# A change to a kernel

A Trainium2 kernel in Tile. Each change is traced through the code before it is run; then its result is given, and at the end why.

## The inputs

From the reference program:

~~~python
D_MODEL = 1024
BATCH = 1
SEQ = 128
DEPTH = 2
DEC_BATCH = 1
DEC_SEQ = 256
PAST_LEN = 128
GRID_W = 64
CHUNK = 128
N_GROUPS_A = 4
D_A = D_MODEL
N_HEADS = 8
HEAD_DIM = D_MODEL // (2 * N_HEADS)
V_DIM = 2 * HEAD_DIM
ATTN_W = N_HEADS * V_DIM
D_FF = ((8 * D_MODEL // 3 + 127) // 128) * 128
IN_W = 2 * D_A + 3 * ATTN_W + 2 * D_MODEL
N_MOD = 9
ROPE_THETA = 10000.0
Q_BLOCK = 128
EPS = 1e-6
kernel_name = 'hybrid_dit_gmlp_diffattn_step'
_first_inputs = setup_inputs
_narrow_inputs = setup_inputs
~~~

The reference program's inputs, by name, type and shape:

~~~text
x_prompt: float32 [1, 128, 1024]
x_sample: float32 [1, 256, 1024]
cache_k: float32 [1, 2, 128, 8, 128]
cache_v: float32 [1, 2, 128, 8, 128]
c: float32 [1, 1024]
c_ctx: float32 [1024]
w_mod: float32 [2, 1024, 9216]
b_mod: float32 [2, 9216]
g_norm: float32 [2, 3, 1024]
ffn1_w13: float32 [2, 1024, 5632]
ffn1_w2: float32 [2, 2816, 1024]
w_in: float32 [2, 1024, 7168]
sgu_gain: float32 [2, 1024]
w_spatial: float32 [2, 4, 128, 128]
b_spatial: float32 [2, 4, 128]
lam: float32 [2, 4, 64]
subln_gain: float32 [2, 128]
w_branch_a: float32 [2, 1024, 1024]
w_branch_b: float32 [2, 1024, 1024]
w_out: float32 [2, 1024, 1024]
ffn2_w13: float32 [2, 1024, 5632]
ffn2_w2: float32 [2, 2816, 1024]
g_final: float32 [1024]
~~~

## The kernel

This version passes the check below. Parts that the changes do not touch are left out, as marked.

~~~python
import math
from contextlib import ExitStack
import concourse.bass as bass
import concourse.tile as tile
from concourse import mybir
from concourse.masks import make_identity
from concourse._compat import with_exitstack
F32 = mybir.dt.float32
F32R = mybir.dt.float32r
AF = mybir.ActivationFunctionType
ALU = mybir.AluOpType
AX = mybir.AxisListType
P = 128
D = 1024
KD = 8
NT = 384
NU = NT + 2
DEPTH = 2
NFF = 22
NH = 8
GRID_W = 64
EPS = 1e-6
SWAP16 = [(i + 16) % 32 for i in range(32)]
RAW_BUFS = 7
PER_HEAD = 27
LO_LAG = 4
ORDER = [(c[0], int(c[1:])) for c in "S0 F1 B0 T1 F3 E0 C0 O2 F4 P1 F1 X2".split()]
W_BUFS = 4
TINY = {"yq": 2, "yv": 2, "ys": 2, "yl": 2, "yb": 3, "y2": 4, "yo": 4, "ye": 4, "yc": 4}
SH1, SC1, GT1, SH2, SC2, GT2, SH3, SC3, GT3 = range(9)
TOK = ((1, 0, 256), (0, 256, 384))
CTXS = slice(256, 384)
LATS = slice(0, 256)
@with_exitstack
def hybrid_step(
    ctx: ExitStack,
    tc: tile.TileContext,
    a: dict,
):
    nc = tc.nc
    T, V, S, G = nc.tensor, nc.vector, nc.scalar, nc.gpsimd
    cp = ctx.enter_context(tc.tile_pool(name="cp", bufs=1))
    sp = ctx.enter_context(tc.tile_pool(name="sp", bufs=1))
    pp = ctx.enter_context(tc.tile_pool(name="pp", bufs=1, space=bass.MemoryType.PSUM))
    def ps_mm():
        return pp.tile([P, 512], F32, tag="mm", name="mm", bufs=4)
    def tmp(w=NT):
        return sp.tile([P, w], F32, tag="t", name="t", bufs=5)
    def tiny(w, tag="y"):
        return sp.tile([P, w], F32, tag=tag, name=tag, bufs=TINY.get(tag, 6))
    ident = cp.tile([P, P], F32, name="ident")
    ones = cp.tile([P, P], F32, name="ones")
    epst = cp.tile([P, 1], F32, name="epst")
    nhalf = cp.tile([P, 4], F32, name="nhalf")
    cos_t = cp.tile([P, 256], F32, name="cos_t")
    sin_t = cp.tile([P, 256], F32, name="sin_t")
    cond = cp.tile([P, KD, 2], F32, name="cond")
    scond = cp.tile([P, KD, 32], F32, name="scond")
    bmod = cp.tile([P, DEPTH, 9, KD], F32, name="bmod")
    gnorm = cp.tile([P, DEPTH, 3, KD], F32, name="gnorm")
    sgain = cp.tile([P, DEPTH, KD], F32, name="sgain")
    sublng = cp.tile([P, DEPTH], F32, name="sublng")
    gfin = cp.tile([P, KD], F32, name="gfin")
    neglam = cp.tile([P, DEPTH], F32, name="neglam")
    modT = cp.tile([P, DEPTH, 9, KD, 2], F32, name="modT")
    amod = cp.tile([P, 3, KD, 2], F32, name="amod")
    x = cp.tile([P, KD, NT], F32, name="x")
    tiled = cp.tile([P, P], F32, name="tiled")
    def slot(i, shape, dt=F32):
        return sp.tile(shape, dt, tag=f"S{i}", name=f"S{i}")
    def duo(p):
        return tuple(slot(2 * p + n, [P, KD, NT], F32R) for n in range(2))
    role = {"X": 3, "Y": 0, "Z": 1, "W": 2}
    jobs = []
    chunks = []
    events = []
    class Job:
        def __init__(self, keys, gen, mods=(), pre=None):
            self.first = len(chunks)
            chunks.extend(keys)
            self.n = len(keys)
            self.gen = gen
            self.mods = mods
            jobs.append(self)
    raw_of = {}
    split_of = {}
    st = {"loaded": 0, "done": 0, "split": 0, "job": 0, "cur": None}
    order = []
    gone = set()
    def plan_order():
        seen = set()
        upto = 0
        def see(key):
            if key not in seen:
                seen.add(key)
                order.append(key)
        for j in jobs:
            for m in j.mods:
                see(m)
            if j.n:
                lim = min(len(chunks), j.first + max(j.n, 1) + W_BUFS - 1)
                if j.n > W_BUFS:
                    lim = min(len(chunks), j.first + W_BUFS)
                while upto < lim:
                    see(chunks[upto])
                    upto += 1
                while upto < min(len(chunks), j.first + j.n + W_BUFS - 1):
                    see(chunks[upto])
                    upto += 1
    def dram_of(key):
        ap = a[key[0]]
        for i in key[1:-1]:
            ap = ap[i]
        return ap[:, key[-1] * 1024:(key[-1] + 1) * 1024]
    def load_next(upto=RAW_BUFS):
        while st["loaded"] < len(order) and st["loaded"] < st["done"] + upto:
            key = order[st["loaded"]]
            t = sp.tile([P, 1024], F32, tag="raw", name="raw", bufs=RAW_BUFS)
            nc.sync.dma_start(out=t, in_=dram_of(key))
            raw_of[key] = t
            st["loaded"] += 1
    def raw_done(key):
        del raw_of[key]
        gone.add(key)
        while st["done"] < st["loaded"] and order[st["done"]] in gone:
            st["done"] += 1
        load_next()
    later = []
    def defer(fn, n):
        later.append([n, fn])
    def run_later(n=1):
        for e in later:
            e[0] -= n
        while later and later[0][0] <= 0:
            later.pop(0)[1]()
    def split_upto(c):
        c = min(c, len(chunks) - 1)
        while st["split"] <= c:
            i = st["split"]
            key = chunks[i]
            raw = raw_of[key]
            hi = sp.tile([P, 1024], F32R, tag="whi", name="whi", bufs=W_BUFS)
            lo = sp.tile([P, 1024], F32R, tag="wlo", name="wlo", bufs=W_BUFS)
            S.activation(out=hi, in_=raw, func=AF.Copy)
            def low(hi=hi, lo=lo, raw=raw, key=key):
                V.tensor_tensor(out=lo, in0=raw, in1=hi.bitcast(F32), op=ALU.subtract)
                raw_done(key)
            defer(low, LO_LAG)
            split_of[i] = (hi, lo)
            st["split"] += 1
    def w_get(c):
        if c >= st["split"] - 1:
            split_upto(c)
            run_later(99)
        split_upto(c + W_BUFS - 1)
        return split_of.pop(c)
    bg = []
    def run_bg(n=1):
        for _ in range(n):
            if bg:
                bg.pop(0)()
# ... lines 162 to 177 left out
    def fill(n):
        for _ in range(n):
            if not step():
                return
    def run_until(job_index):
        while st["job"] < job_index or (st["job"] == job_index and st["cur"] is not None):
            if not step():
                return
    def mm3(ps, w_hi, w_lo, r_hi, r_lo, first, last):
        T.matmul(ps, lhsT=w_hi, rhs=r_hi, start=first, stop=False)
        T.matmul(ps, lhsT=w_lo, rhs=r_hi, start=False, stop=False)
        T.matmul(ps, lhsT=w_hi, rhs=r_lo, start=False, stop=last)
    def col_job(key, rhs, evac, n=NT, beside=()):
        def gen(c):
            hi, lo = w_get(c)
            ps = ps_mm()
            r_hi, r_lo = rhs()
            for kt in range(KD):
                sl = slice(kt * P, (kt + 1) * P)
                mm3(ps[:, :n], hi[:, sl], lo[:, sl], r_hi[:, kt, :], r_lo[:, kt, :], kt == 0, kt == KD - 1)
                for at, f in beside:
                    if at == kt:
                        f()
                yield
            evac(ps[:, :n])
        Job([key], gen)
    def lead_group(keys, evacs, l, i):
        def gen(c):
            n = len(keys)
            split_upto(c + n)
            run_later(99)
            ws = [split_of.pop(c + e) for e in range(n)]
            pss = [ps_mm() for _ in range(n)]
            r_hi, r_lo = rhs_u()
            seq = [(e, kt) for kt in range(5) for e in range(n)]
            seq += [(e, kt) for e in range(n) for kt in range(5, KD)]
            for at, (e, kt) in enumerate(seq):
                if at == 6:
                    norm_stats()
                if at == 14:
                    norm_bcast()
                sl = slice(kt * P, (kt + 1) * P)
                hi, lo = ws[e]
                mm3(pss[e][:, :NU], hi[:, sl], lo[:, sl], r_hi[:, kt, :], r_lo[:, kt, :], kt == 0, kt == KD - 1)
                if kt == KD - 1:
                    evacs[e](pss[e][:, :NU])
                    split_upto(c + n + 1 + e)
                yield
        Job(keys, gen)
    def lead(keys, evacs, l, i, pc_sh):
        lead_group(keys[:3], evacs[:3], l, i)
        make = make_h(l, i, pc_sh)
        n = len(keys) - 3
        at = [divmod(e * (KD * n - 6) // KD + 2, KD) for e in range(KD)]
        for e in range(n):
            beside = [(kt, lambda k=k: make(k)) for k, (j, kt) in enumerate(at) if j == e]
            col_job(keys[3 + e], rhs_u, evacs[3 + e], NU, beside)
    def start_group(keys, rhs, evacs, make):
        q_keys = [[("w_mod0", n, q, e) for n in range(2) for e in range(2)] for q in range(4)]
        late = {}
        def products(q):
            big = pp.tile([P, 2, 512], F32, tag="sc", name="sc")
            ms = []
            for n in range(2):
                raws = [raw_of[k] for k in q_keys[q][2 * n:2 * n + 2]]
                ps = big[:, 0, n * 256:(n + 1) * 256]
                for kk in range(2):
                    for g in range(4):
                        kt = 2 * g + kk
                        T.matmul(
                            ps[32 * g:32 * g + 32, :], lhsT=scond[:, kt, :], rhs=raws[kt // 4][:, kt % 4 * 256:(kt % 4 + 1) * 256],
                            start=kk == 0, stop=kk == 1, tile_position=(0, 32 * g))
                if q == 3:
                    for k in q_keys[q][2 * n:2 * n + 2]:
                        raw_done(k)
            for n in range(2):
                t = tmp(256)
                S.activation(out=t, in_=big[:, 0, n * 256:(n + 1) * 256], func=AF.Copy)
                ms.append(t)
            late[q] = (big, ms)
        def finish(q):
            big, ms = late.pop(q)
            dts = slice(2 * q, 2 * q + 2)
            for n, pc in enumerate((SC1, SH1)):
                for f in range(2):
                    T.transpose(
                        out=big[:, 1, n * 256 + f * P:n * 256 + (f + 1) * P], in_=ms[n][:, f * P:(f + 1) * P],
                        identity=ident)
                t = tiny(4, "yq").rearrange("p (f n) -> p f n", f=2)
                V.tensor_reduce(
                    out=t, in_=big[:, 1, n * 256:(n + 1) * 256].rearrange("p (f g x) -> p f x g", f=2, g=4)[:, :, 0:2, :],
                    op=ALU.add, axis=AX.X)
                V.tensor_tensor(
                    out=modT[:, 0, pc, dts, :], in0=t,
                    in1=bmod[:, 0, pc, dts].unsqueeze(2).to_broadcast([P, 2, 2]), op=ALU.add)
                if n == 0:
                    V.scalar_tensor_tensor(
                        out=amod[:, 0, dts, :], in0=modT[:, 0, pc, dts, :], scalar=1.0,
                        in1=gnorm[:, 0, 0, dts].unsqueeze(2).to_broadcast([P, 2, 2]), op0=ALU.add, op1=ALU.mult)
        def gen(c):
            n = len(keys)
            nst["h"] = duo(role["Y"])
            norm_stats()
            split_upto(c + 1)
            products(0)
            norm_bcast()
            run_later(99)
            finish(0)
            make(0)
            make(1)
            split_upto(c + n - 1)
            run_later(99)
            ws = [split_of.pop(c + i) for i in range(n)]
            pss = [ps_mm() for _ in range(n)]
            r_hi, r_lo = rhs()
            for q in range(4):
                seq = [(i, kt) for kt in (2 * q, 2 * q + 1) for i in range(n)]
                if q == 3:
                    seq = [(i, kt) for i in range(n) for kt in (6, 7)]
                for e, (i, kt) in enumerate(seq):
                    if q < 3 and e == 1:
                        products(q + 1)
                    if q < 3 and e == 3:
                        finish(q + 1)
                        make(2 * q + 2)
                        make(2 * q + 3)
                    sl = slice(kt * P, (kt + 1) * P)
                    hi, lo = ws[i]
                    mm3(pss[i][:, :NT], hi[:, sl], lo[:, sl], r_hi[:, kt, :], r_lo[:, kt, :], kt == 0, kt == KD - 1)
                    if kt == KD - 1:
                        evacs[i](pss[i][:, :NT])
                        if i == 0:
                            split_upto(c + n)
                    yield
        Job(keys, gen, mods=keys + q_keys[3])
    def tokmajor_job(keys, lhs, evac, mods=None):
        state = {}
        def mk(i):
            def gen(c):
                hi, lo = w_get(c)
                if i == 0:
                    state["ps"] = [ps_mm() for _ in range(3)]
                l_hi, l_lo = lhs()
                for k2 in range(2):
                    kt = 2 * i + k2
                    sl = slice(k2 * 512, (k2 + 1) * 512)
                    for j in range(3):
                        ts_ = slice(j * P, (j + 1) * P)
                        ps = state["ps"][j]
                        first, last = kt == 0, kt == KD - 1
                        T.matmul(ps, lhsT=l_hi[:, kt, ts_], rhs=hi[:, sl], start=first, stop=False)
                        T.matmul(ps, lhsT=l_hi[:, kt, ts_], rhs=lo[:, sl], start=False, stop=False)
                        T.matmul(ps, lhsT=l_lo[:, kt, ts_], rhs=hi[:, sl], start=False, stop=last)
                        if j == 0:
                            yield
                        elif j == 1:
                            yield
                        else:
                            yield
                            yield
                if i == 3:
                    for j in range(3):
                        evac(j, state["ps"][j])
            return gen
        for i in range(4):
            Job([keys[i]], mk(i))
            if mods:
                mods.put()
    def split_act(dst_hi, dst_lo, src, lag=1):
        S.activation(out=dst_hi, in_=src, func=AF.Copy)
        def low():
            V.tensor_tensor(out=dst_lo, in0=src, in1=dst_hi.bitcast(F32), op=ALU.subtract)
        if lag:
            defer(low, lag)
        else:
            low()
    def mod_finish(l, pc):
        if pc in (SC1, SC2, SC3):
            i = pc // 3
            V.scalar_tensor_tensor(
                out=amod[:, i], in0=modT[:, l, pc], scalar=1.0,
                in1=gnorm[:, l, i, :].unsqueeze(2).to_broadcast([P, KD, 2]), op0=ALU.add, op1=ALU.mult)
        elif pc in (GT1, GT2, GT3):
            V.tensor_scalar(out=modT[:, l, pc], in0=modT[:, l, pc], scalar1=0.5, scalar2=None, op0=ALU.mult)
    def mod_piece(l, pc):
        acc = [sp.tile([P, 1024], F32, tag="KA", name="acc", bufs=2) for _ in range(2)]
        for kt in range(KD):
            key = ("w_mod", l, pc, kt // 2, kt % 2)
            raw = raw_of[key]
            for n in range(2):
                s = scond[:, kt, n:n + 1]
                if kt == 0:
                    V.tensor_scalar(out=acc[n], in0=raw, scalar1=s, scalar2=None, op0=ALU.mult)
                else:
                    V.scalar_tensor_tensor(
                        out=acc[n], in0=raw, scalar=s, in1=acc[n], op0=ALU.mult, op1=ALU.add)
            raw_done(key)
            yield
        red = sp.tile([P, 2, 32], F32, tag="red", name="red")
        for n in range(2):
            V.tensor_reduce(
                out=red[:, n, :], in_=acc[n].rearrange("p (b c) -> p b c", c=32), op=ALU.add, axis=AX.X,
                apply_transpose=True)
        yield
        ps = pp.tile([P, 64], F32, tag="ms", name="ms")
        T.matmul(ps, lhsT=tiled, rhs=red.rearrange("p n b -> p (n b)"), start=True, stop=True)
        ps4 = ps.rearrange("p (n d g) -> p g d n", n=2, g=4)
        for g in range(4):
            rows = slice(32 * g, 32 * g + 32)
            V.tensor_tensor(
                out=modT[rows, l, pc], in0=ps4[rows, g],
                in1=bmod[rows, l, pc, :].unsqueeze(2).to_broadcast([32, KD, 2]), op=ALU.add)
        mod_finish(l, pc)
        yield
    class Mods:
        def __init__(self, *pieces):
            self.todo = []
            for l, pc in pieces:
                it = [None]
                for n in range(10):
                    ks = [("w_mod", l, pc, n // 2, n % 2)] if n < KD else []
                    self.todo.append((it, l, pc, ks))
        def take(self):
            it, l, pc, ks = self.todo.pop(0)
            def go():
                if it[0] is None:
                    it[0] = mod_piece(l, pc)
                next(it[0])
            return go, ks
        def put(self, n=1):
            for _ in range(n):
                if not self.todo:
                    return
                go, ks = self.take()
                def gen(c, go=go):
                    go()
                    return iter(())
                Job([], gen, mods=ks)
        def rest(self):
            self.put(len(self.todo))
    nst = {}
    def norm_sq(dt):
        if dt == 0:
            nst["acc"] = sp.tile([P, NT], F32, tag="at", name="acc")
            S.activation(out=nst["acc"], in_=x[:, dt, :], func=AF.Square)
            return
        sq = tmp()
        S.activation(out=sq, in_=x[:, dt, :], func=AF.Square)
        V.tensor_tensor(out=nst["acc"], in0=nst["acc"], in1=sq, op=ALU.add)
    def rsqrt(v, w, E):
        r = tiny(w, "yr")
        e = tiny(w, "ye")
        G.tensor_tensor(out=r, in0=v, in1=nhalf[:, 0:w], op=ALU.pow)
        E.tensor_tensor(out=e, in0=v, in1=r, op=ALU.mult)
        if E is G:
            G.tensor_tensor(out=e, in0=e, in1=r, op=ALU.mult)
            G.tensor_scalar(out=e, in0=e, scalar1=-0.5, scalar2=1.5, op0=ALU.mult, op1=ALU.add)
            G.tensor_tensor(out=r, in0=e, in1=r, op=ALU.mult)
        else:
            E.scalar_tensor_tensor(out=e, in0=e, scalar=-0.5, in1=r, op0=ALU.mult, op1=ALU.mult)
            E.scalar_tensor_tensor(out=r, in0=e, scalar=1.5, in1=r, op0=ALU.add, op1=ALU.mult)
        return r
    def norm_stats():
        stt = pp.tile([P, 3, 2], F32, tag="ms", name="ms")
        for j in range(3):
            sl = slice(j * P, (j + 1) * P)
            T.matmul(stt[:, j, :], lhsT=nst["acc"][:, sl], rhs=ones[:, 0:2], start=True, stop=True)
        v = tiny(3, "yv")
        V.tensor_scalar(
            out=v, in0=stt[:, :, 0], scalar1=1.0 / D, scalar2=EPS, op0=ALU.mult, op1=ALU.add)
        nst["r"] = rsqrt(v, 3, V)
    def norm_bcast():
        r = nst["r"]
        ps = pp.tile([P, NT], F32, tag="ms", name="ms")
        dg = tmp()
        for j in range(3):
            sl = slice(j * P, (j + 1) * P)
            V.tensor_scalar(out=dg[:, sl], in0=ident, scalar1=r[:, j:j + 1], scalar2=None, op0=ALU.mult)
        T.matmul(ps[:, 0:P], lhsT=ones, rhs=dg[:, 0:P], start=True, stop=True)
        T.matmul(ps[:, P:NT], lhsT=ones, rhs=dg[:, P:NT], start=True, stop=True)
        nst["rb"] = sp.tile([P, NT], F32, tag="at", name="rb")
        S.activation(out=nst["rb"], in_=ps, func=AF.Copy)
    def make_h0(l, i, pc_sh):
        def make(kt):
            h_hi, h_lo = nst["h"]
            t = tmp()
            for n, s0, s1 in TOK:
                V.scalar_tensor_tensor(
                    out=t[:, s0:s1], in0=x[:, kt, s0:s1], scalar=amod[:, i, kt, n:n + 1],
                    in1=nst["rb"][:, s0:s1], op0=ALU.mult, op1=ALU.mult)
            bias = modT[:, l, pc_sh, kt, :]
            for n, s0, s1 in TOK:
                S.activation(
                    out=h_hi[:, kt, s0:s1], in_=t[:, s0:s1], func=AF.Identity, bias=bias[:, n:n + 1])
            for n, s0, s1 in TOK:
                V.scalar_tensor_tensor(
                    out=h_lo[:, kt, s0:s1], in0=t[:, s0:s1], scalar=bias[:, n:n + 1],
                    in1=h_hi[:, kt, s0:s1].bitcast(F32), op0=ALU.add, op1=ALU.subtract)
        return make
    def make_h(l, i, pc_sh):
        xr = {}
        def scaled(kt):
            if kt < KD:
                xr[kt] = tmp()
                t = xr[kt]
                G.tensor_tensor(out=t, in0=x[:, kt, :], in1=nst["rb"], op=ALU.mult)
                for n, s0, s1 in TOK:
                    G.tensor_scalar(
                        out=t[:, s0:s1], in0=t[:, s0:s1], scalar1=amod[:, i, kt, n:n + 1],
                        scalar2=modT[:, l, pc_sh, kt, n:n + 1], op0=ALU.mult, op1=ALU.add)
        def make(kt):
            if kt == 0:
                nst["h"] = duo(role["Y"])
                scaled(0)
            scaled(kt + 1)
            t = xr.pop(kt)
            split_act(nst["h"][0][:, kt, :], nst["h"][1][:, kt, :], t)
        return make
    def make_u(l, i, kt):
        if kt == 0:
            nst["u"] = tuple(slot(2 * role["Y"] + n, [P, KD, NU], F32R) for n in range(2))
        u_hi, u_lo = nst["u"]
        for n, s0, s1 in TOK:
            S.activation(
                out=u_hi[:, kt, s0:s1], in_=x[:, kt, s0:s1], func=AF.Copy, scale=amod[:, i, kt, n:n + 1])
        for n, s0, s1 in TOK:
            V.scalar_tensor_tensor(
                out=u_lo[:, kt, s0:s1], in0=x[:, kt, s0:s1], scalar=amod[:, i, kt, n:n + 1],
                in1=u_hi[:, kt, s0:s1].bitcast(F32), op0=ALU.mult, op1=ALU.subtract)
        if kt == KD - 2:
            sh = modT[:, l, 3 * i]
            S.activation(out=u_hi[:, :, NT:NU], in_=sh, func=AF.Copy)
            V.tensor_tensor(
                out=u_lo[:, :, NT:NU], in0=sh, in1=u_hi[:, :, NT:NU].bitcast(F32), op=ALU.subtract)
    def turn():
        role["X"], role["Y"] = role["Y"], role["X"]
    def rhs_u():
        return nst["u"]
    def normed(ps, out):
        b = tiny(2, "yb")
        V.tensor_copy(out=b, in_=ps[:, NT:NU])
        V.tensor_tensor(out=out, in0=ps[:, 0:NT], in1=nst["rb"], op=ALU.mult)
        return b
    def rhs_h():
        return nst["h"]
    def update_x(l, pc, dt, ps, after):
        for n, s0, s1 in TOK:
            V.scalar_tensor_tensor(
                out=x[:, dt, s0:s1], in0=ps[:, s0:s1], scalar=modT[:, l, pc, dt, n:n + 1],
                in1=x[:, dt, s0:s1], op0=ALU.mult, op1=ALU.add)
        if after is not None:
            norm_sq(dt)
            make_u(*after, dt)
        else:
            final_part(dt)
    junk = []
    def warm(n):
        if not junk:
            junk.append(pp.tile([P, P], F32, tag="tp", name="tp"))
        for _ in range(n):
            T.matmul(junk[0], lhsT=ones, rhs=ones, start=True, stop=True)
    def final_part(dt):
        if dt == 0:
            nst["y"] = slot(2 * role["Y"], [P, KD, NT])
        if dt < KD - 1:
            norm_sq(dt)
        else:
            nst["last"] = tmp()
            S.activation(out=nst["last"], in_=x[:, dt, :], func=AF.Square)
        S.activation(out=nst["y"][:, dt, :], in_=x[:, dt, :], func=AF.Copy, scale=gfin[:, dt:dt + 1])
    def final_sums(n):
        if n == 0:
            nst["st"] = pp.tile([P, 2, 3, 2], F32, tag="ms", name="ms")
        for j in range(3):
            sl = slice(j * P, (j + 1) * P)
            T.matmul(
                nst["st"][:, n, j, :], lhsT=nst["acc" if n == 0 else "last"][:, sl], rhs=ones[:, 0:2],
                start=True, stop=True)
        if n == 0:
            nst["v"] = tiny(3, "yv")
            V.tensor_scalar(
                out=nst["v"], in0=nst["st"][:, 0, :, 0], scalar1=1.0 / D, scalar2=EPS, op0=ALU.mult, op1=ALU.add)
        else:
            V.scalar_tensor_tensor(
                out=nst["v"], in0=nst["st"][:, 1, :, 0], scalar=1.0 / D, in1=nst["v"], op0=ALU.mult, op1=ALU.add)
    def final():
        warm(8)
        final_sums(1)
        r = rsqrt(nst["v"], 3, V)
        warm(9)
        ps = pp.tile([P, NT], F32, tag="ms", name="ms")
        dg = tmp()
        for j in range(3):
            sl = slice(j * P, (j + 1) * P)
            V.tensor_scalar(out=dg[:, sl], in0=ident, scalar1=r[:, j:j + 1], scalar2=None, op0=ALU.mult)
        T.matmul(ps[:, 0:P], lhsT=ones, rhs=dg[:, 0:P], start=True, stop=True)
        T.matmul(ps[:, P:NT], lhsT=ones, rhs=dg[:, P:NT], start=True, stop=True)
        rb = sp.tile([P, NT], F32, tag="at", name="rb")
        S.activation(out=rb, in_=ps, func=AF.Copy)
        y = nst["y"]
        for dt in range(2):
# ... lines 579 to 584 left out
    def ffn(l, i, w13, w2, mods, after, n13):
# ... lines 586 to 588 left out
        def g_tile(f):
            b = f // 8
            if b not in g:
                g[b] = duo(role["ZXW"[b]])
            return g[b][0][:, f % 8, :], g[b][1][:, f % 8, :]
        s_of = {}
        def gate_evac(f, u):
            def e(ps):
                s = s_of[f] = tmp()
                if not u:
                    S.activation(out=s, in_=ps, func=AF.Silu)
                    return
                b = normed(ps, s)
                for n, s0, s1 in TOK:
                    S.activation(out=s[:, s0:s1], in_=s[:, s0:s1], func=AF.Silu, bias=b[:, n:n + 1])
            return e
# ... lines 605 to 640 left out
            def gen(c):
                hi, lo = w_get(c)
                for t in range(8):
                    dt, kt = divmod(ci * 8 + t, NFF)
                    if kt == 0:
                        pst["ps"] = ps_mm()
                    ps = pst["ps"]
                    sl = slice(t * P, (t + 1) * P)
                    a_hi, a_lo = g_tile(kt)
                    mm3(ps[:, :NT], hi[:, sl], lo[:, sl], a_hi, a_lo, kt == 0, kt == NFF - 1)
                    if after is None and (dt, kt) == (KD - 1, 12):
                        final_sums(0)
                    yield
                    if kt == NFF - 1:
                        update_x(l, pc_gt, dt, ps[:, :NT], after)
# ... lines 656 to 661 left out
    def mixer(l, mods, after):
        lam_init = 0.8 - 0.6 * math.exp(-0.3 * l)
        m = {}
        def spare(p, n, shape):
            return slot(2 * role[p] + n, shape)
        def u_evac(f):
            def e(ps):
                if "u" not in m:
                    m["u"] = spare("Z", 0, [P, KD, NT])
                t = m["u"][:, f, :]
                b = normed(ps, t)
                for n, s0, s1 in TOK:
                    S.activation(
                        out=t[:, s0:s1], in_=t[:, s0:s1], func=AF.Gelu_apprx_tanh, bias=b[:, n:n + 1])
            return e
        def zv_evac(hf):
            def e(j, ps):
                if "zv" not in m:
                    m["zv"] = spare("X", 0, [P, 3, D])
                    m["ssq"] = tiny(6, "ys")
                z = m["zv"][:, j, hf * 512:(hf + 1) * 512]
                S.activation(out=z, in_=ps, func=AF.Gelu_apprx_tanh)
                S.activation(out=ps, in_=z, func=AF.Square, accum_out=m["ssq"][:, 2 * j + hf:2 * j + hf + 1])
            return e
        def sgu_prep():
            m["ws"] = sp.tile([P, 4, P], F32, tag="e", name="ws", bufs=2)
            nc.sync.dma_start(out=m["ws"], in_=a["w_spatial"][l])
            m["bb"] = sp.tile([P, 4, P], F32, tag="e", name="bb", bufs=2)
            nc.sync.dma_start(out=m["bb"], in_=a["b_spatial"][l].partition_broadcast(P))
        def sgu_norm():
            q = m["ssq"].rearrange("p (j f) -> p j f", f=2)
            v = tiny(3, "yv")
            V.tensor_tensor(out=v, in0=q[:, :, 0], in1=q[:, :, 1], op=ALU.add)
            V.tensor_scalar(out=v, in0=v, scalar1=1.0 / D, scalar2=EPS, op0=ALU.mult, op1=ALU.add)
            m["r"] = rsqrt(v, 3, G)
        def sgu_scale(j):
            V.tensor_scalar(
                out=m["zv"][:, j, :], in0=m["zv"][:, j, :], scalar1=m["r"][:, j:j + 1],
                scalar2=None, op0=ALU.mult)
        def sgu_block(cb):
            def f():
                if "a" not in m:
                    m["a"] = duo(role["W"])
                ps = pp.tile([P, 3, P], F32, tag="tp", name="tp")
                g = cb // 2
                for j in range(3):
                    T.matmul(
                        ps[:, j, :], lhsT=m["zv"][:, j, cb * P:(cb + 1) * P], rhs=m["ws"][:, g, :],
                        start=True, stop=True)
                t = tmp()
                V.scalar_tensor_tensor(
                    out=t.rearrange("p (j q) -> p j q", j=3), in0=ps, scalar=sgain[:, l, cb:cb + 1],
                    in1=m["bb"][:, g:g + 1, :].to_broadcast([P, 3, P]), op0=ALU.mult, op1=ALU.add)
                V.tensor_tensor(out=t, in0=t, in1=m["u"][:, cb, :], op=ALU.mult)
                split_act(m["a"][0][:, cb, :], m["a"][1][:, cb, :], t)
            return f
        def flush_bg():
            while bg:
                run_bg(1)
            run_later(99)
        qf, kf, vc = {}, {}, {}
        def rope(lat):
            sw = tmp(256)
            V.stream_shuffle(out=sw, in_=lat, mask=SWAP16)
            V.tensor_tensor(out=sw, in0=sw, in1=sin_t, op=ALU.mult)
            V.tensor_tensor(out=lat, in0=lat, in1=cos_t, op=ALU.mult)
            V.tensor_tensor(out=lat, in0=lat, in1=sw, op=ALU.add)
        def q_evac(h):
            def e(ps):
                qf[h] = sp.tile([P, NT], F32, tag="qf", name="qf", bufs=2)
                S.activation(out=qf[h], in_=ps, func=AF.Copy)
                rope(qf[h][:, LATS])
            return e
        def k_evac(h):
            def e(ps):
                t = sp.tile([P, 512], F32, tag="kf", name="kf", bufs=2)
                nc.sync.dma_start(out=t[:, 0:P], in_=a["cache_k"][l, h])
                vc[h] = sp.tile([P, P], F32, tag="vc", name="vc", bufs=2)
                nc.sync.dma_start(out=vc[h], in_=a["cache_v"][l, h])
                S.activation(out=t[:, P:512], in_=ps, func=AF.Copy)
                nc.sync.dma_start(out=a["new_k"][l, h], in_=t[:, 384:512])
                rope(t[:, P:384])
                kf[h] = t
            return e
        def v_evac(hf):
            def e(j, ps):
                if "v" not in m:
                    m["v"] = spare("Z", 1, [P, 3, D])
                sl = slice(hf * 512, (hf + 1) * 512)
                if j == 1:
                    V.tensor_copy(out=m["v"][:, j, sl], in_=ps)
                else:
                    S.activation(out=m["v"][:, j, sl], in_=ps, func=AF.Copy)
                if j == 2:
                    nc.sync.dma_start(out=a["new_v"][l][:, sl], in_=m["v"][:, 2, sl])
            return e
        tg = {}
        def gate_evac(which, f):
            def e(ps):
                if which == 0:
                    if "ma" not in m:
                        m["ma"] = spare("Z", 0, [P, KD, NT])
                    t = m["ma"][:, f, :]
                else:
                    if f % 2 == 0:
                        tg["t"] = sp.tile([P, 2, NT], F32, tag="e", name="tg", bufs=2)
                    t = tg["t"][:, f % 2, :]
                S.activation(out=t, in_=ps, func=AF.Tanh, scale=0.5)
            return e
        def a_rhs():
            flush_bg()
            return m["a"]
        def a_evac(f):
            def e(ps):
                V.scalar_tensor_tensor(
                    out=m["ma"][:, f, :], in0=m["ma"][:, f, :], scalar=1.0, in1=ps, op0=ALU.add, op1=ALU.mult)
            return e
        def b_evac(f):
            def e(ps):
                if "mg" not in m:
                    m["mg"] = duo(role["W"])
                t = tg["t"][:, f % 2, :]
                V.scalar_tensor_tensor(out=t, in0=t, scalar=1.0, in1=ps, op0=ALU.add, op1=ALU.mult)
                V.tensor_tensor(out=t, in0=t, in1=m["ma"][:, f, :], op=ALU.add)
                split_act(m["mg"][0][:, f, :], m["mg"][1][:, f, :], t)
            return e
        def wk(pair, half):
            return ("w_in", l, pair, half)
        Job([], lambda c: iter_once(lambda: (turn(), sgu_prep())))
        lead([wk(f // 2, f % 2) for f in range(8)], [u_evac(f) for f in range(8)], l, 1, SH2)
        def push_sgu():
            bg.append(sgu_norm)
            bg.append(lambda: (sgu_scale(0), sgu_scale(1)))
            bg.append(lambda: (sgu_scale(2), sgu_block(0)()))
            for cb in range(1, KD):
                bg.append(sgu_block(cb))
        tokmajor_job([wk(4, 0), wk(4, 1), wk(5, 0), wk(5, 1)], rhs_h, zv_evac(0), mods)
        tokmajor_job([wk(6, 0), wk(6, 1), wk(7, 0), wk(7, 1)], rhs_h, zv_evac(1), mods)
        Job([], lambda c: iter_once(push_sgu))
        col_job(wk(8, 0), rhs_h, q_evac(0))
        col_job(wk(8, 1), rhs_h, k_evac(0))
        vk = [wk(16 + i // 2, i % 2) for i in range(8)]
        tokmajor_job(vk[:4], rhs_h, v_evac(0), mods)
        tokmajor_job(vk[4:], rhs_h, v_evac(1))
        att_start = len(jobs)
        side = []
        for f in range(0, KD, 2):
            side += [("ga", f), ("ga", f + 1), ("ba", f), ("ba", f + 1)]
        pos, hq = 0, 1
        qk_job = {}
        while side or hq < NH:
            if hq < NH and (not side or pos + 8 > PER_HEAD * hq - 28):
                col_job(wk(8 + hq, 0), rhs_h, q_evac(hq))
                col_job(wk(8 + hq, 1), rhs_h, k_evac(hq))
                qk_job[hq] = len(jobs)
                hq += 1
                pos += 16
            else:
                kind, f = side.pop(0)
                if kind == "ga":
                    col_job(wk(20 + f // 2, f % 2), rhs_h, gate_evac(0, f))
                else:
                    col_job(("w_branch_a", l, f // 2, f % 2), a_rhs, a_evac(f))
                pos += 8
        att_end = len(jobs)
        def rhs_b():
            return m["b"]
        def rhs_m():
            return m["mg"]
# ... lines 831 to 838 left out
        for f in range(KD):
            col_job(("w_out", l, f // 2, f % 2), rhs_m, lambda ps, f=f: update_x(l, GT2, f, ps, after))
        units = [(h, j) for h in range(NH) for j in range(3)]
        us = {}
        def phase_s(n):
            h, j = units[n]
            keys = slice(0, 384) if j < 2 else slice(384, 512)
            nk = keys.stop - keys.start
            sc = pp.tile([P, 2, 512], F32, tag="sc", name="sc")
            js = slice(j * P, (j + 1) * P)
            for i in range(2):
                rows = slice(i * 64, (i + 1) * 64)
                T.matmul(sc[:, i, 0:nk], lhsT=qf[h][rows, js], rhs=kf[h][rows, keys], start=True, stop=True)
            mx = tiny(2, "ym")
            V.tensor_reduce(out=mx, in_=sc[:, :, 0:nk], op=ALU.max, axis=AX.X)
            V.tensor_scalar(out=mx, in0=mx, scalar1=-0.125, scalar2=None, op0=ALU.mult)
            us[n] = dict(sc=sc, mx=mx, nk=nk)
        def phase_e(n):
            u = us[n]
            sc, mx, nk = u["sc"], u["mx"], u["nk"]
            e = sp.tile([P, 2, NT], F32, tag="e", name="e", bufs=2)
            z = tiny(2, "yz")
            for i in range(2):
                S.activation(
                    out=e[:, i, 0:nk], in_=sc[:, i, 0:nk], func=AF.Exp, scale=0.125,
                    bias=mx[:, i:i + 1], accum_out=z[:, i:i + 1])
            u.update(e=e, z=z)
        def phase_c(n):
            u = us[n]
            e, z, nk = u["e"], u["z"], u["nk"]
            c = tiny(1, "yc")
            V.reciprocal(out=c, in_=z[:, 1:2])
            V.scalar_tensor_tensor(
                out=c, in0=z[:, 0:1], scalar=neglam[:, l:l + 1], in1=c, op0=ALU.mult, op1=ALU.mult)
            V.scalar_tensor_tensor(
                out=e[:, 0, 0:nk], in0=e[:, 1, 0:nk], scalar=c, in1=e[:, 0, 0:nk], op0=ALU.mult, op1=ALU.add)
        def phase_t(n):
            u = us[n]
            nk = u["nk"]
            tp = pp.tile([P, NT], F32, tag="tp", name="tp")
            for b in range(nk // P):
                sl = slice(b * P, (b + 1) * P)
                T.transpose(out=tp[:, sl], in_=u["e"][:, 0, sl], identity=ident)
            at = sp.tile([P, NT], F32, tag="at", name="at", bufs=1)
            S.activation(out=at[:, 0:nk], in_=tp[:, 0:nk], func=AF.Copy)
            u["at"] = at
# ... lines 885 to 905 left out
        def phase_o(n):
            u = us[n]
            ob = tmp(P)
            S.activation(out=ob, in_=u["o"], func=AF.Copy, scale=u["r"])
            u["ob"] = ob
        def phase_x(n):
            h, j = units[n]
            u = us.pop(n)
            if "b" not in m:
                m["b"] = duo(role["X"])
            tp = pp.tile([P, P], F32, tag="ms", name="ms")
            T.transpose(out=tp, in_=u["ob"], identity=ident)
            js = slice(j * P, (j + 1) * P)
            hi, lo = m["b"][0][:, h, js], m["b"][1][:, h, js]
            S.activation(out=hi, in_=tp, func=AF.Copy, scale=sublng[:, l:l + 1])
            V.scalar_tensor_tensor(
                out=lo, in0=tp, scalar=sublng[:, l:l + 1], in1=hi.bitcast(F32), op0=ALU.mult, op1=ALU.subtract)
# ... lines 923 to 940 left out
    def iter_once(f):
        f()
        return iter(())
    def small_loads():
        for t, n in ((sgain, "sgu_gain"), (sublng, "subln_gain"), (gfin, "g_final"), (cos_t, "cos"), (sin_t, "sin")):
            nc.sync.dma_start(out=t, in_=a[n])
        lamb = sp.tile([P, DEPTH, 4, 64], F32, tag="e", name="lamb", bufs=2)
        nc.sync.dma_start(out=lamb.rearrange("p l r d -> p (l r d)"), in_=a["lam"].partition_broadcast(P))
        nst["lamb"] = lamb
    def lambdas():
        lamb = nst.pop("lamb")
        lp = tmp(256).rearrange("p (l r d) -> p l r d", l=2, r=2)
        lv = lamb.rearrange("p l (r two) d -> p l r two d", two=2)
        V.tensor_tensor(out=lp, in0=lv[:, :, :, 0, :], in1=lv[:, :, :, 1, :], op=ALU.mult)
        le = tiny(4, "yl")
        le3 = le.rearrange("p (l r) -> p l r", l=2)
        V.tensor_reduce(out=le3, in_=lp, op=ALU.add, axis=AX.X)
        S.activation(out=le, in_=le, func=AF.Exp)
        V.tensor_tensor(out=neglam, in0=le3[:, :, 1], in1=le3[:, :, 0], op=ALU.subtract)
        for l in range(DEPTH):
            lam_init = 0.8 - 0.6 * math.exp(-0.3 * l)
            V.tensor_scalar(out=neglam[:, l:l + 1], in0=neglam[:, l:l + 1], scalar1=-lam_init, scalar2=None, op0=ALU.add)
            V.tensor_scalar(out=sublng[:, l:l + 1], in0=sublng[:, l:l + 1], scalar1=1.0 - lam_init, scalar2=None, op0=ALU.mult)
    marks = []
    def pieces(l, *pcs):
        return [(l, pc) for pc in pcs]
    ffn(0, 0, "ffn1_w13", "ffn1_w2", Mods(*pieces(0, SC2, GT1, SH2, GT2)), (0, 1), 26)
    marks.append(mixer(0, Mods(*pieces(0, SC3, SH3)), (0, 2)))
    ffn(0, 2, "ffn2_w13", "ffn2_w2", Mods(*pieces(0, GT3), *pieces(1, SC1, SH1, GT1)), (1, 0), 26)
    ffn(1, 0, "ffn1_w13", "ffn1_w2", Mods(*pieces(1, SC2, SH2, GT2, SC3)), (1, 1), 26)
    marks.append(mixer(1, Mods(*pieces(1, SH3)), (1, 2)))
    ffn(1, 2, "ffn2_w13", "ffn2_w2", Mods(*pieces(1, GT3)), None, 10)
    plan_order()
    with tc.manual_schedule():
        make_identity(nc, ident)
        V.memset(ones, 1.0)
        V.memset(nhalf, -0.5)
        V.memset(scond, 0.0)
        nc.scalar.dma_start(out=cond, in_=a["cond"])
        for kt in range(0, KD, 2):
            nc.sync.dma_start(out=x[:, kt:kt + 2, :], in_=a["x"][:, kt:kt + 2, :])
        for q in range(3):
            for n in range(2):
                t = slot(2 * role["ZWX"[q]] + n, [P, 2048])
                nc.sync.dma_start(out=t, in_=a["w_mod0"][n, q])
                for e in range(2):
                    raw_of[("w_mod0", n, q, e)] = t[:, e * 1024:(e + 1) * 1024]
            if q == 0:
                load_next(4)
        load_next()
        for e in range(4):
            V.tensor_copy(
                out=tiled[32 * e:32 * e + 32, :].rearrange("p (a b) -> p a b", a=4),
                in_=ident[32 * e:32 * e + 32, 32 * e:32 * e + 32].unsqueeze(1).to_broadcast([32, 4, 32]))
        S.activation(out=scond[:, :, 0:2], in_=cond, func=AF.Silu)
        for t, n in ((bmod, "b_mod"), (gnorm, "g_norm")):
            nc.scalar.dma_start(out=t, in_=a[n])
        for dt in range(KD):
            norm_sq(dt)
        for start, att in marks:
            run_until(start)
            att()
        while step():
            pass
        run_later(99)
        final()
def _cols(w, n0, n):
    L = w.shape[0]
    t = w[:, :, n0:n0 + n].reshape(L, 8, 128, n // 256, 2, 128)
    return t.transpose(0, 3, 2, 4, 1, 5).reshape(L, n // 256, 128, 2048)
def _rows(w, n0):
    L = w.shape[0]
    t = w[:, :, n0:n0 + 1024].reshape(L, 2, 4, 128, 2, 512)
    return t.transpose(0, 4, 1, 3, 2, 5).reshape(L, 4, 128, 2048)
def kernel(**inputs):
    import numpy as np
    import concourse.bacc as _bacc
    import concourse.tile as _tile
# ... lines 1019 to 1022 left out
    L = DEPTH
    arr = {}
    xa = np.concatenate([i["x_sample"][0], i["x_prompt"][0]], axis=0)
    arr["x"] = xa.T.reshape(8, 128, 384).transpose(1, 0, 2)
    arr["cond"] = np.stack([i["c_ctx"], i["c"][0]], axis=1).reshape(8, 128, 2).transpose(1, 0, 2)
    arr["w_mod"] = i["w_mod"].reshape(L, 4, 2, 128, 9, 1024).transpose(0, 4, 1, 3, 2, 5).reshape(L, 9, 4, 128, 2048)
    arr["w_mod0"] = i["w_mod"][0, :, 0:2048].reshape(8, 128, 2, 4, 256)[:, :, ::-1].transpose(2, 3, 1, 0, 4).reshape(2, 4, 128, 2048)
# ... lines 1030 to 1038 left out
    arr["w_in"] = np.concatenate(
        [_cols(w, 0, 1024), _rows(w, 1024), qk, _rows(w, 4096), _cols(w, 5120, 1024), _cols(w, 6144, 1024)], axis=1)
    for n in ("w_branch_a", "w_branch_b", "w_out"):
        arr[n] = _cols(i[n], 0, 1024)
# ... lines 1043 to 1053 left out
    p = np.arange(128)
    ang = np.where(((p % 64) < 32)[:, None], row[None, :], col[None, :]) * fr[p % 16][:, None]
    arr["cos"] = np.cos(ang).astype(np.float32)
    arr["sin"] = (np.where((p % 32) < 16, -1.0, 1.0)[:, None] * np.sin(ang)).astype(np.float32)
# ... lines 1058 to 1060 left out
    for k, v in arr.items():
        arrays[f"in_{k}"] = c(v)
        aps[k] = nc.dram_tensor(f"in_{k}", v.shape, _mybir.dt.float32, kind="ExternalInput").ap()
    for k, s in outs.items():
        aps[k] = nc.dram_tensor(f"out_{k}", s, _mybir.dt.float32, kind="ExternalOutput").ap()
# ... lines 1066 to 1074 left out
~~~

## The check

Each version is built for the chip and then run in the instruction-level simulator with its race detector on. The run must end, and the outputs must be finite and agree with the reference within bounds. A version can fail by a data race, a semaphore race, a deadlock, NaN or inf, wrong values, a read of memory that it has not written, or a refusal by the build. The simulator fills memory that was never written with NaN and refuses most reads of bytes that still belong to an earlier tile. Tile gives a tile its slot at its first write; tiles of one tag take their slots in the order in which the code first writes them, while other ready work may be reordered; a deadlock over slots is found when the kernel is built. The race detector takes semaphore waits and drains, with what follows from them, as order. Queue order serves between TensorE's matmuls and transposes, except in the row-tile case below; on another engine it does not order a compute instruction's write after an earlier compute instruction's read, whatever the distance. It also counts as data races, when nothing orders them, two engines on one PSUM bank and 32-partition quadrant, reads included; two matmuls from different row tiles of one tiling mode into one bank and quadrant; and two Pool instructions in which different Q7 cores both read or both write the same 16 partitions, the cores being counted from each operand's start partition. A wait on an engine's compute instruction covers its earlier compute instructions. Most reads of SBUF or PSUM bytes last written under another tensor's name are refused, padding included.

## Change 1, to the kernel above

~~~diff
--- before.py
+++ after.py
@@ -24,7 +24,7 @@
 RAW_BUFS = 7
 PER_HEAD = 27
 LO_LAG = 4
-ORDER = [(c[0], int(c[1:])) for c in "S0 F1 B0 T1 F3 E0 C0 O2 F4 P1 F1 X2".split()]
+ORDER = [(c[0], int(c[1:])) for c in "S0 F1 B0 T1 X3 F3 E0 C0 O2 F4 P1 F1".split()]
 W_BUFS = 4
 TINY = {"yq": 2, "yv": 2, "ys": 2, "yl": 2, "yb": 3, "y2": 4, "yo": 4, "ye": 4, "yc": 4}
 SH1, SC1, GT1, SH2, SC2, GT2, SH3, SC3, GT3 = range(9)
@@ -55,7 +55,7 @@
     cos_t = cp.tile([P, 256], F32, name="cos_t")
     sin_t = cp.tile([P, 256], F32, name="sin_t")
     cond = cp.tile([P, KD, 2], F32, name="cond")
-    scond = cp.tile([P, KD, 32], F32, name="scond")
+    scond = cp.tile([P, KD, 34], F32, name="scond")
     bmod = cp.tile([P, DEPTH, 9, KD], F32, name="bmod")
     gnorm = cp.tile([P, DEPTH, 3, KD], F32, name="gnorm")
     sgain = cp.tile([P, DEPTH, KD], F32, name="sgain")
@@ -237,38 +237,34 @@
         late = {}
         def products(q):
             big = pp.tile([P, 2, 512], F32, tag="sc", name="sc")
-            ms = []
-            for n in range(2):
-                raws = [raw_of[k] for k in q_keys[q][2 * n:2 * n + 2]]
-                ps = big[:, 0, n * 256:(n + 1) * 256]
-                for kk in range(2):
+            ps = big[:, 0, 0:256]
+            for kk in range(2):
+                for n in range(2):
+                    raws = [raw_of[k] for k in q_keys[q][2 * n:2 * n + 2]]
                     for g in range(4):
                         kt = 2 * g + kk
                         T.matmul(
-                            ps[32 * g:32 * g + 32, :], lhsT=scond[:, kt, :], rhs=raws[kt // 4][:, kt % 4 * 256:(kt % 4 + 1) * 256],
-                            start=kk == 0, stop=kk == 1, tile_position=(0, 32 * g))
-                if q == 3:
-                    for k in q_keys[q][2 * n:2 * n + 2]:
-                        raw_done(k)
-            for n in range(2):
-                t = tmp(256)
-                S.activation(out=t, in_=big[:, 0, n * 256:(n + 1) * 256], func=AF.Copy)
-                ms.append(t)
-            late[q] = (big, ms)
+                            ps[32 * g:32 * g + 32, :], lhsT=scond[:, kt, 2 - 2 * n:34 - 2 * n],
+                            rhs=raws[kt // 4][:, kt % 4 * 256:(kt % 4 + 1) * 256],
+                            start=kk + n == 0, stop=kk + n == 2, tile_position=(0, 32 * g))
+            if q == 3:
+                for k in q_keys[q]:
+                    raw_done(k)
+            t = tmp(256)
+            S.activation(out=t, in_=ps, func=AF.Copy)
+            late[q] = (big, t)
         def finish(q):
-            big, ms = late.pop(q)
+            big, m = late.pop(q)
             dts = slice(2 * q, 2 * q + 2)
+            for f in range(2):
+                T.transpose(out=big[:, 1, f * P:(f + 1) * P], in_=m[:, f * P:(f + 1) * P], identity=ident)
+            t = tiny(8, "yq").rearrange("p (f n) -> p f n", f=2)
+            V.tensor_reduce(
+                out=t, in_=big[:, 1, 0:256].rearrange("p (f g x) -> p f x g", f=2, g=4)[:, :, 0:4, :],
+                op=ALU.add, axis=AX.X)
             for n, pc in enumerate((SC1, SH1)):
-                for f in range(2):
-                    T.transpose(
-                        out=big[:, 1, n * 256 + f * P:n * 256 + (f + 1) * P], in_=ms[n][:, f * P:(f + 1) * P],
-                        identity=ident)
-                t = tiny(4, "yq").rearrange("p (f n) -> p f n", f=2)
-                V.tensor_reduce(
-                    out=t, in_=big[:, 1, n * 256:(n + 1) * 256].rearrange("p (f g x) -> p f x g", f=2, g=4)[:, :, 0:2, :],
-                    op=ALU.add, axis=AX.X)
                 V.tensor_tensor(
-                    out=modT[:, 0, pc, dts, :], in0=t,
+                    out=modT[:, 0, pc, dts, :], in0=t[:, :, 2 * n:2 * n + 2],
                     in1=bmod[:, 0, pc, dts].unsqueeze(2).to_broadcast([P, 2, 2]), op=ALU.add)
                 if n == 0:
                     V.scalar_tensor_tensor(
@@ -277,13 +273,16 @@
         def gen(c):
             n = len(keys)
             nst["h"] = duo(role["Y"])
+            warm(28)
             norm_stats()
+            split_upto(c)
+            products(0)
+            run_later(99)
             split_upto(c + 1)
-            products(0)
             norm_bcast()
-            run_later(99)
             finish(0)
             make(0)
+            run_later(99)
             make(1)
             split_upto(c + n - 1)
             run_later(99)
@@ -295,9 +294,9 @@
                 if q == 3:
                     seq = [(i, kt) for i in range(n) for kt in (6, 7)]
                 for e, (i, kt) in enumerate(seq):
-                    if q < 3 and e == 1:
+                    if q < 3 and e == (3, 1, 1)[q]:
                         products(q + 1)
-                    if q < 3 and e == 3:
+                    if q < 3 and e == (6, 3, 3)[q]:
                         finish(q + 1)
                         make(2 * q + 2)
                         make(2 * q + 3)
@@ -365,7 +364,7 @@
             key = ("w_mod", l, pc, kt // 2, kt % 2)
             raw = raw_of[key]
             for n in range(2):
-                s = scond[:, kt, n:n + 1]
+                s = scond[:, kt, 2 + n:3 + n]
                 if kt == 0:
                     V.tensor_scalar(out=acc[n], in0=raw, scalar1=s, scalar2=None, op0=ALU.mult)
                 else:
@@ -439,9 +438,12 @@
         return r
     def norm_stats():
         stt = pp.tile([P, 3, 2], F32, tag="ms", name="ms")
+        accs = nst.pop("more", []) + [nst["acc"]]
         for j in range(3):
             sl = slice(j * P, (j + 1) * P)
-            T.matmul(stt[:, j, :], lhsT=nst["acc"][:, sl], rhs=ones[:, 0:2], start=True, stop=True)
+            for e, acc in enumerate(accs):
+                T.matmul(
+                    stt[:, j, :], lhsT=acc[:, sl], rhs=ones[:, 0:2], start=e == 0, stop=e == len(accs) - 1)
         v = tiny(3, "yv")
         V.tensor_scalar(
             out=v, in0=stt[:, :, 0], scalar1=1.0 / D, scalar2=EPS, op0=ALU.mult, op1=ALU.add)
@@ -530,12 +532,10 @@
             make_u(*after, dt)
         else:
             final_part(dt)
-    junk = []
     def warm(n):
-        if not junk:
-            junk.append(pp.tile([P, P], F32, tag="tp", name="tp"))
+        junk = pp.tile([P, P], F32, tag="tp", name="tp")
         for _ in range(n):
-            T.matmul(junk[0], lhsT=ones, rhs=ones, start=True, stop=True)
+            T.matmul(junk, lhsT=ones, rhs=ones, start=True, stop=True)
     def final_part(dt):
         if dt == 0:
             nst["y"] = slot(2 * role["Y"], [P, KD, NT])
@@ -790,10 +790,10 @@
         Job([], lambda c: iter_once(lambda: (turn(), sgu_prep())))
         lead([wk(f // 2, f % 2) for f in range(8)], [u_evac(f) for f in range(8)], l, 1, SH2)
         def push_sgu():
+            bg.append(lambda: None)
             bg.append(sgu_norm)
-            bg.append(lambda: (sgu_scale(0), sgu_scale(1)))
-            bg.append(lambda: (sgu_scale(2), sgu_block(0)()))
-            for cb in range(1, KD):
+            bg.append(lambda: [sgu_scale(j) for j in range(3)])
+            for cb in range(KD):
                 bg.append(sgu_block(cb))
         tokmajor_job([wk(4, 0), wk(4, 1), wk(5, 0), wk(5, 1)], rhs_h, zv_evac(0), mods)
         tokmajor_job([wk(6, 0), wk(6, 1), wk(7, 0), wk(7, 1)], rhs_h, zv_evac(1), mods)
@@ -992,11 +992,18 @@
             V.tensor_copy(
                 out=tiled[32 * e:32 * e + 32, :].rearrange("p (a b) -> p a b", a=4),
                 in_=ident[32 * e:32 * e + 32, 32 * e:32 * e + 32].unsqueeze(1).to_broadcast([32, 4, 32]))
-        S.activation(out=scond[:, :, 0:2], in_=cond, func=AF.Silu)
+        S.activation(out=scond[:, :, 2:4], in_=cond, func=AF.Silu)
         for t, n in ((bmod, "b_mod"), (gnorm, "g_norm")):
             nc.scalar.dma_start(out=t, in_=a[n])
-        for dt in range(KD):
+        for dt in range(4):
             norm_sq(dt)
+        nst["more"] = [tmp(), tmp()]
+        for dt in range(4, KD):
+            more = nst["more"][dt // 2 - 2]
+            sq = more if dt % 2 == 0 else tmp()
+            S.activation(out=sq, in_=x[:, dt, :], func=AF.Square)
+            if dt % 2:
+                V.tensor_tensor(out=more, in0=more, in1=sq, op=ALU.add)
         for start, att in marks:
             run_until(start)
             att()
~~~

### Trace

1. The diff, hunk by hunk.
 - `ORDER`: phase X moves from lag 2 at the end to lag 3 after T1. It touches `ob` (tag "t"), PSUM tag "ms" and `m["b"]`.
 - `scond` grows from 32 to 34 columns.
 - `products`/`finish`: both n go into one 256-column PSUM area, with one "t" tile, two transposes, one reduce and an 8-wide "yq".
 - `gen`: `warm(28)`, reordered splits, shifted trip numbers.
 - `mod_piece`: columns 2+n.
 - `norm_stats`: sums several accumulators.
 - `warm`: a new "tp" tile per call.
 - `push_sgu`: 11 entries instead of 10.
 - Prologue: Silu into columns 2:4, and squares spread over `acc` and two "t" tiles.

2. `scond`. `V.memset(scond, 0.0)` covers all 34 columns, then `S.activation(out=scond[:, :, 2:4]...)` writes the values. For n=0 the weights are columns 2:34, so the values are stationary columns 0 and 1. For n=1 they are 0:32, so the values are columns 2 and 3. Both slices are 32 wide and written. `mod_piece` reads 2+n, the same values as before. Any reader in a left-out line is not visible.

3. Accumulation in `products`. For g=0 the order is (kk,n) = (0,0) start, (0,1), (1,0), (1,1) stop; g=1..3 are alike on rows 32g..32g+31. Does one start wipe another group? The Trainium skill's PSUM page bounds a start's clearing to the bank and the written quadrants. The four g groups lie in four quadrants, and each has exactly one start, its first matmul. Column tiles with full K are not separate row tiles. Rows 32g+0,1 therefore hold n=0, rows 32g+2,3 hold n=1, and rows 4..31 hold zeros. All 128 rows are written, so the Copy reads finite data.

4. `finish`. The transposes fill `big[:, 1, 0:256]`, and column f*128+32g+j holds value j. The view "(f g x)" has x=32; `0:4` gives [P,2,4,4] summed over g into [P,2,4], which fits `tiny(8)`. `t[:, :, 2*n:2*n+2]` is [P,2,2]. n=0 is SC1 because the host array reverses that axis with `[:, :, ::-1]`. Only one tensor input comes from PSUM.

5. Order of `products` and `finish` on the single "sc" slot. Trips are 0 before the loop, then products(1) at e=3 and finish(1) at e=6 of q=0, then e=1 and e=3 for q=1 and q=2. Each `late.pop` precedes the next products, so no slot wait points forward. Question: is e=6 ever reached? It needs 2n≥7, with n=len(keys), and the call is left out. `load_next(4)` and `split_upto(c + n)` being postponed until weight 0 is used point to n=4 (8 trips); n above 4 would exceed the four "mm" banks. With n=4, make(2) and make(3) come at e=6 of q=0, before q=1 reads kt=2. The middle trip (q=1) makes 4 and 5, and q=2 makes 6 and 7.

6. `raw_done` in `products(3)` now follows all 16 matmuls, and the raws are fetched earlier in the same call, so no lookup of a deleted key arises. `split_upto(c)` then `run_later(99)` runs the low half of weight 0 and frees one raw. The refill DMA then has a slot whose readers are already issued. Four whi/wlo slots serve weights c..c+3.

7. `norm_stats`. dt 0..3 go to `acc`, 4 and 5 to more[0], 6 and 7 to more[1]; the even dt is the first write, the odd one adds. Each j runs three matmuls, start on e=0, stop on e=2. The next j's start clears bits only, and the finished columns keep their data. Later calls pop an empty list and use `acc` alone, which `norm_sq` then fills for all 8.
 Slots of "t": sq1, sq2, sq3, more0, sq5, then more1 and sq7 reuse sq1's and sq2's slots, freed by VectorE adds already issued. Two stay held until `norm_stats`, leaving three; no cycle.

8. `warm`. "tp" is one bank with one slot. Each junk tile's only users are its own TensorE matmuls, after which it is releasable. `ones` is memset in full before use. `final` calls it twice, each with its own tile. Nobody reads junk, so no value or bank reader is exposed. `warm` is defined before any `gen` runs.

9. `ORDER`. In iteration n, O(n-2) writes `ob`, and X reads it in iteration n+1, after T. Does the longer life starve "t"? `ob` is held across F4, P1, F1, S, F1, B, T. Printed users in between are `sw` in rope (consumed in the same call) and one `sgu_block` tile until its deferred low. Those are about three of five; phase_p is left out. "ms" in X: the transpose and both reads are inside X, so that slot closes there. Could u["o"] sit in "ms"? In the old order P(n-1), X(n-2), with O(n-1) only in the next iteration, X would have waited on a later read over one slot and never built; so it does not. The tail: X(23) now needs iteration 26, and the loop bound is left out; lags are data in `ORDER`, but no printed line settles it.

10. `push_sgu`. Order stays norm, three scales, blocks 0..7, with an empty entry first; `bg.pop(0)()` accepts it. `zv` shares a slot tag with `m["b"]`, whose first write moves from the end of iteration 2 to just after T1 in iteration 3. `flush_bg` in `a_rhs` closes the reader of `m["a"]`. When `step` runs the queue is left out.

11. Space. Slots: S0, S1, S6, S7 at 12352 and S2..S5 at 12288 make 98560. raw 28672, whi/wlo 32768, x 12288, t 7680, KA 8192, e 6144, at 1536, qf/kf/vc 8192, remaining constants 7072, red 256, visible or listed tinies 1440. The sum is 212800 against about 208 KiB, `scond` adding 64. "yq" goes from 16 to 32 bytes, inside its padding. It fits on the printed lines; tags in left-out lines cannot be added.

12. Weighing. No printed line yields a fault. The riskiest new access is the shared PSUM area with two n per quadrant, closed by `start=kk + n == 0` on one group per quadrant. Remaining doubts are the attention tail, the tight space and n=4. The forecast is a pass.

Verdict before the run: it passes the check (chance of passing: 82 in 100).

### Result

The version passed the check. It also gave the right result on a Trainium2 chip.

## Why change 1 passed

A near version deadlocked:

~~~text
DeadlockException: Deadlock detected!
Tile tp_3544 (needed by I-3545, InstMatmult from kernel.py::710) is waiting for a slot of tag 'tp' (without tag= or offset=, a tile's tag is its name) of pool 'pp' (bufs=1); all of that tag's slots are held by tp_152.
Tile raw_3566 (needed by I-3567, InstDMACopy from kernel.py::119) is waiting for a slot of tag 'raw' (without tag= or offset=, a tile's tag is its name) of pool 'sp' (bufs=7); all of that tag's slots are held by raw_3370, raw_3383, raw_3398, raw_3417, raw_3436, raw_3484, raw_3528.
If the tiles on a line above must be live at the same time, raise bufs= for their tag or give some of them another tag.
[cut]
~~~

From that version to this one:

~~~diff
--- before.py
+++ after.py
@@ -533,10 +533,8 @@
         else:
             final_part(dt)
-    junk = []
     def warm(n):
-        if not junk:
-            junk.append(pp.tile([P, P], F32, tag="tp", name="tp"))
+        junk = pp.tile([P, P], F32, tag="tp", name="tp")
         for _ in range(n):
-            T.matmul(junk[0], lhsT=ones, rhs=ones, start=True, stop=True)
+            T.matmul(junk, lhsT=ones, rhs=ones, start=True, stop=True)
     def final_part(dt):
         if dt == 0:
~~~

The place most easily broken is the new `warm(28)` at the head of the start group's `gen`. It writes a tile of tag "tp", of which the message gives `bufs=1`. `sgu_block` and `phase_t` later need the same tag.

The line that keeps it right is `junk = pp.tile([P, P], F32, tag="tp", name="tp")` inside `warm`. Each call has its own tile, whose only accesses are that call's matmuls, so the slot can be released before the next user.

The near version kept one tile in `junk = []` and used `junk[0]` again in `final()`, after all attention. Its message says tp_3544 waits while the only slot is held by tp_152. tp_152 is likely the warm-up tile and I-3545 likely the first `sgu_block` matmul. The slot waits for an access in `final()`, which lies behind that matmul. The raw line is likely a consequence of the same stall.

The list also stands in the kernel before change 1, which passes too. There the printed calls to `warm` are only in `final()`, after every other "tp" user, so holding the slot cost nothing.

The deciding rule, that a slot stays held while a later access to its tile remains, follows from the message together with the code.

The trace in hindsight. The forecast was right. Step 8 decided it: a tile per call, touched only by its own matmuls, "after which it is releasable", and "`final` calls it twice, each with its own tile". It did not name the later "tp" users, `sgu_block` and `phase_t`, but the closing line is the right one.



Recounted: 16 matmuls per products call, 11 queue entries, seven "t" tiles over five slots in the prologue, 212800 bytes. Step 5 took n=4 from indirect signs, since the call is left out. Steps 9 and 10 leaned on the unseen attention loop, and step 11 on unseen tags. The pass settles for this build that the tail of the attention loop, the "t" slots and the space hold. The separate chip result confirms the values.

To carry over. When a helper that caches one tile of a one-slot tag gains an earlier call, check whether its last use lies behind other users of that tag; a tile per call lets the slot go between them.
